# A change to a kernel

A Trainium2 kernel in Tile. Each change is traced through the code before it is run; then its result is given, and at the end why.

## The inputs

From the reference program:

~~~python
D_MODEL = 1024
BATCH = 1
SEQ = 1024
DEPTH = 1
N_MEM = 256
EPS = 1e-6
MIX_WIDTH = D_MODEL
ATTN_WIDTH = MIX_WIDTH // 2
ATTN_HEAD_DIM = 64
ATTN_Q_HEADS = ATTN_WIDTH // ATTN_HEAD_DIM
ATTN_KV_HEADS = ATTN_Q_HEADS // 4
ATTN_KV_WIDTH = ATTN_KV_HEADS * ATTN_HEAD_DIM
WINDOW = 128
BLOCK = 128
HGRN_WIDTH = MIX_WIDTH - ATTN_WIDTH
HGRN_VAL_DIM = 128
HGRN_HEADS = HGRN_WIDTH // HGRN_VAL_DIM
HGRN_KEY_DIM = 128
HGRN_FDIM = HGRN_HEADS * HGRN_KEY_DIM
CHUNK = 64
IN_SPLITS = (ATTN_WIDTH, ATTN_KV_WIDTH, ATTN_KV_WIDTH, HGRN_FDIM, HGRN_FDIM, HGRN_WIDTH, HGRN_WIDTH)
IN_PROJ_WIDTH = sum(IN_SPLITS)
CA_HEADS = 4
CA_HEAD_DIM = D_MODEL // CA_HEADS
CA_WIDTH = CA_HEADS * CA_HEAD_DIM
D_FF = 2816
CONV_WIDTH = 3
kernel_name = "hybrid_swa_sink_hgrn2_memxattn_convffn"
_first_inputs = setup_inputs
_narrow_inputs = setup_inputs
~~~

The reference program's inputs, by name, type and shape:

~~~text
x: float32 [1, 1024, 1024]
mem: float32 [1, 256, 1024]
mix_pre_norm: float32 [1, 1024]
w_in: float32 [1, 1024, 2816]
attn_sinks: float32 [1, 8]
hgrn_lb_logits: float32 [2, 512]
hgrn_out_norm: float32 [1, 128]
w_out: float32 [1, 1024, 1024]
mix_post_norm: float32 [1, 1024]
ca_pre_norm: float32 [1, 1024]
mem_norm: float32 [1, 1024]
ca_wq: float32 [1, 1024, 1024]
ca_wk: float32 [1, 1024, 1024]
ca_wv: float32 [1, 1024, 1024]
ca_wo: float32 [1, 1024, 1024]
ca_post_norm: float32 [1, 1024]
ffn_pre_norm: float32 [1, 1024]
ffn_w_up: float32 [1, 1024, 5632]
ffn_conv_w: float32 [1, 3, 5632]
ffn_conv_b: float32 [1, 5632]
ffn_w_down: float32 [1, 2816, 1024]
ffn_post_norm: float32 [1, 1024]
~~~

## The kernel

This version passes the check below. Parts that the changes do not touch are left out, as marked.

~~~python
from contextlib import ExitStack
import numpy as np
import concourse.bass as bass
import concourse.tile as tile
from concourse import mybir
from concourse._compat import with_exitstack
F32 = mybir.dt.float32
F32R = mybir.dt.float32r
U8 = mybir.dt.uint8
AF = mybir.ActivationFunctionType
ALU = mybir.AluOpType
AX = mybir.AxisListType
PSUM = bass.MemoryType.PSUM
DRAM = bass.MemoryType.DRAM
P = 128
T = 1024
D = 1024
NM = 256
NB = T // P
KD = D // P
DFF = 2816
NF = DFF // P
EPS = 1e-6
NEG = -1e30
LEVELS = (1, 2, 4, 8, 16)
SWA_WAIT = 3
LEV_WAIT = 2
C_QA, C_KA, C_VA, C_QH, C_FH, C_IH, C_GH = 0, 512, 640, 768, 1280, 1792, 2304
@with_exitstack
def tile_layer(ctx: ExitStack, tc: tile.TileContext, a: dict, out: bass.AP):
    nc = tc.nc
    pe, act, dve, pool, sp = nc.tensor, nc.scalar, nc.vector, nc.gpsimd, nc.sync
    cpool = ctx.enter_context(tc.tile_pool(name="cpool", bufs=1))
    up = ctx.enter_context(tc.tile_pool(name="up", bufs=44))
    hs = ctx.enter_context(tc.tile_pool(name="hs", bufs=3))
    hh = ctx.enter_context(tc.tile_pool(name="hh", bufs=3))
    st = ctx.enter_context(tc.tile_pool(name="st", bufs=4))
    pj_pool = ctx.enter_context(tc.tile_pool(name="pj", bufs=2, space=PSUM))
    sm_pool = ctx.enter_context(tc.tile_pool(name="sm", bufs=4, space=PSUM))
    dram = ctx.enter_context(tc.tile_pool(name="dram", bufs=1, space=DRAM))
    count = [0]
    def nm(s):
        count[0] += 1
        return f"{s}_{count[0]}"
    def U(s, shape=(P, 1024), dt=F32):
        return up.tile(list(shape), dt, tag="u", name=nm(s))
    def HS(s, shape=(P, 1024), dt=F32):
        return hs.tile(list(shape), dt, tag="hs", name=nm(s))
    def HH(s, shape=(P, 1024), dt=F32):
        return hh.tile(list(shape), dt, tag="hh", name=nm(s))
    def ST(s, n):
        return st.tile([P, n], F32, tag=f"{s}{n}", name=nm(s))
    def PJ(s, shape=(P, 1024)):
        return pj_pool.tile(list(shape), F32, tag="pj", name=nm(s))
    def SM(s, shape=(P, 512)):
        return sm_pool.tile(list(shape), F32, tag="sm", name=nm(s))
    def split(src, hi, lo, eng=dve):
        act.copy(hi, src)
        eng.tensor_tensor(lo, src, hi.bitcast(F32), op=ALU.subtract)
    def split_u(src, s, shape=(P, 1024), eng=dve):
        hi, lo = U(s + "h", shape, F32R), U(s + "l", shape, F32R)
        split(src, hi, lo, eng)
        return hi, lo
    def rstd(ss, n=1, eps=EPS):
        r = ST("rstd", n)
        pool.tensor_scalar(r, ss, eps, None, op0=ALU.add)
        pool.tensor_tensor(r, r, mhalf[:, :n], op=ALU.pow)
        return r
    def mean_sq(src, junk):
        ss = ST("ss", 1)
        act.activation(junk, src, AF.Square, scale=1.0 / 32, accum_out=ss)
        return ss
    def bcast_row(v, s, alloc):
        t = alloc(s)
        sp.dma_start(t, v.rearrange("(a n) -> a n", a=1).to_broadcast([P, D]))
        return t
    late = tc.keep_in_program_order
    ident = cpool.tile([P, P], F32, name="ident")
    dve.memset(ident, 0.0)
    pool.affine_select(out=ident, in_=ident, compare_op=ALU.not_equal, fill=1.0,
                       base=0, pattern=[[-1, P]], channel_multiplier=1)
    mhalf = cpool.tile([P, 8], F32, name="mhalf")
    dve.memset(mhalf, -0.5)
    def load_x(tb, alloc):
        t = alloc("x")
        sp.dma_start(t, a["x"][tb * P:(tb + 1) * P, :])
        return t
    def tok_norm(xt, wrow, h):
        r = rstd(mean_sq(xt, h if h is not xt else U("sq")))
        dve.scalar_tensor_tensor(h, xt, r[:, 0:1], wrow, op0=ALU.mult, op1=ALU.mult)
        return h
    def new_half(s):
        return [(U(s + "h", (P, 2, 512), F32R), U(s + "l", (P, 2, 512), F32R)) for _ in range(4)]
    def turn_block(h, dst, b):
        c = slice(b * P, (b + 1) * P)
        for g in range(2):
            ps = SM("tp", (P, 4, P))
            for i in range(4):
                ft = g * 4 + i
                pe.transpose(ps[:, i, :], h[:, ft * P:(ft + 1) * P], ident)
            for i in range(2):
                act.copy(dst[2 * g + i][0][:, :, c], ps[:, 2 * i:2 * i + 2, :])
            for i in range(2):
                hi, lo = dst[2 * g + i]
                dve.tensor_tensor(lo[:, :, c], ps[:, 2 * i:2 * i + 2, :], hi[:, :, c].bitcast(F32), op=ALU.subtract)
    w_in, w_out, w_up, w_dn = a["w_in"], a["w_out"], a["ffn_w_up"], a["ffn_w_down"]
    def cols(w, *cs):
        return ("cols", [(w, c, n) for c, n in cs])
    def rows(w, *rs):
        return ("rows", [(w, r, n) for r, n in rs])
# ... lines 111 to 127 left out
    def load_next():
# ... lines 129 to 147 left out
        loaded.append(t)
    def ahead(la, sa):
        while len(loaded) < min(taken[0] + la, cap[0]):
            load_next()
        while len(ready) < min(taken[0] + sa, cap[0]):
# ... lines 153 to 160 left out
            ready.append(t)
    def weight(la=3, sa=1):
        taken[0] += 1
        ahead(la, 0)
        ahead(0, sa)
        r = ready[taken[0] - 1]
        ready[taken[0] - 1] = None
        return r
    lanes = [[], []]
    def tick():
        for lane in lanes:
            if lane:
                try:
                    next(lane[0])
                except StopIteration:
                    lane.pop(0)
    def drain():
        while any(lanes):
            tick()
    def feat_part(ps, wp, hts, t0, n):
        whi, wlo = wp
        half, c = t0 // 512, t0 % 512
        m = 0
        for k in range(KD):
            hhi, hlo = hts[half][k // 2]
            for l, r in ((whi, hhi), (whi, hlo), (wlo, hhi)):
                pe.matmul(ps[:, t0:t0 + n], l[:, k, :], r[:, k % 2, c:c + n],
                          start=(m == 0), stop=(m == 23))
                m += 1
    def feat(ps, wp, hts):
        whi, wlo = wp
        for k in range(KD):
            for j, (l, sel) in enumerate(((whi, 0), (whi, 1), (wlo, 0))):
                for half in range(2):
                    pe.matmul(ps[:, half * 512:(half + 1) * 512], l[:, k, :],
                              hts[half][k // 2][sel][:, k % 2, :],
                              start=(k == 0 and j == 0), stop=(k == KD - 1 and j == 2))
            tick()
    def to_tokens(src, s):
        dst = U(s, (P, NB, P))
        ps = PJ("tt", (P, NB, P))
        for b in range(NB):
            pe.transpose(ps[:, b, :], src[:, b * P:(b + 1) * P], ident)
        act.copy(dst, ps)
        return dst
    def wide_block(ps, wp, hts, tb):
        half, c = tb // 4, (tb % 4) * P
        m = 0
        for k in range(KD):
            hhi, hlo = hts[half][k // 2]
            whi, wlo = wp[k // 4]
            for l, r in ((hhi, whi), (hhi, wlo), (hlo, whi)):
                pe.matmul(ps[:, tb % 4, :], l[:, k % 2, c:c + P], r[:, k % 4, :],
                          start=(m == 0), stop=(m == 23))
                m += 1
            if k % 4 == 3:
                tick()
# ... lines 218 to 225 left out
    ps_k = PJ("pk")
    va, vh0 = U("va", (P, NB, P)), U("vh", (P, NB, P))
    for tb in range(2):
        tok_norm(xs[tb], wrow, xs[tb])
    for q in range(4):
        if q == 0:
            first = [weight(2, 0)]
        for tb in (2 * q, 2 * q + 1):
            turn_block(xs[tb], hT[tb // 4], tb % 4)
        if q == 0:
            first.append(weight(3, 0))
        if q < 3:
            for tb in (2 * q + 2, 2 * q + 3):
                tok_norm(xs[tb], wrow, xs[tb])
        else:
            ahead(3, 1)
        feat_part(ps_k, first[0], hT, q * 256, 256)
        if q % 2 == 0:
            ps_v = PJ("pv", (P, 4, 256))
        for tb in (2 * q, 2 * q + 1):
            wide_block(ps_v, first[1], hT, tb)
        if q % 2 == 1:
            act.copy(va[:, 2 * q - 2:2 * q + 2, :], ps_v[:, :, :P])
            act.copy(vh0[:, 2 * q - 2:2 * q + 2, :], ps_v[:, :, P:])
    ka = U("ka")
    act.copy(ka, ps_k)
    pv1 = HH("pv1", (P, 2, P))
    par = cpool.tile([P, 192], F32, name="par")
    late(sp.dma_start(pv1[0:1, 0, :], a["hgrn_out_norm"].rearrange("(r n) -> r n", n=P)))
    late(sp.dma_start(pv1[1:9, 0, :], a["hgrn_lb_logits"].rearrange("l (r n) -> (l r) n", n=P)))
    late(sp.dma_start(pv1[9:53, 0, :], a["ffn_conv_b"].rearrange("(r n) -> r n", n=P)))
    late(sp.dma_start(pv1[53:97, 0, :], a["ffn_conv_w"][0].rearrange("(r n) -> r n", n=P)))
    late(sp.dma_start(pv1[0:44, 1, :], a["ffn_conv_w"][1].rearrange("(r n) -> r n", n=P)))
    late(sp.dma_start(pv1[44:88, 1, :], a["ffn_conv_w"][2].rearrange("(r n) -> r n", n=P)))
    pst = SM("pst")
    pe.transpose(pst[:, 0:97], pv1[:97, 0, :], ident[:97, :97])
    pe.transpose(pst[:, 97:185], pv1[:88, 1, :], ident[:88, :88])
    late(dve.tensor_copy(par[:, :185], pst[:, :185]))
    for i in range(3):
        c = 53 + 44 * i + NF
        dve.tensor_scalar(par[:, c + 1:c + NF], par[:, c + 1:c + NF], -1.0, None, op0=ALU.mult)
    onw = cpool.tile([P, 1], F32, name="onw")
    dve.tensor_scalar(onw, par[:, 0:1], float(P ** 0.5), None, op0=ALU.mult)
    def conv_b(j):
        return par[:, 9 + j:10 + j]
    def conv_w(i, j):
        c = 53 + 44 * i + j
        return par[:, c:c + 1]
    lbm = cpool.tile([P, 4], F32, name="lbm")
    lb = cpool.tile([P, 4], F32, name="lb")
    omlb = cpool.tile([P, 4], F32, name="omlb")
    ksc = cpool.tile([P, 4], F32, name="ksc")
    e0 = cpool.tile([P, 8], F32, name="e0")
    dve.tensor_tensor(lbm, par[:, 1:5], par[:, 5:9], op=ALU.max)
    dve.tensor_tensor(e0[:, 0:4], par[:, 1:5], lbm, op=ALU.subtract)
    dve.tensor_tensor(e0[:, 4:8], par[:, 5:9], lbm, op=ALU.subtract)
    act.activation(e0, e0, AF.Exp)
    dve.tensor_tensor(lbm, e0[:, 0:4], e0[:, 4:8], op=ALU.add)
    dve.reciprocal(lbm, lbm)
    dve.tensor_tensor(lb, e0[:, 0:4], lbm, op=ALU.mult)
    dve.tensor_tensor(omlb, e0[:, 4:8], lbm, op=ALU.mult)
    dve.tensor_scalar(ksc, omlb, float(P ** -0.5), None, op0=ALU.mult)
    sink = cpool.tile([P, 8], F32, name="sink")
    late(sp.dma_start(sink, a["attn_sinks"].rearrange("(a n) -> a n", a=1).to_broadcast([P, 8])))
    swam = cpool.tile([P, 2 * P], F32, name="swam")
    late(sp.dma_start(swam, a["swa_mask"]))
    lvm = cpool.tile([P, 6, 32], U8, name="lvm")
    lvf = HS("lvf", (P, 6, 32))
    late(sp.dma_start(lvf, a["lev_mask"]))
    late(dve.tensor_copy(lvm, lvf))
    AT = U("AT", (P, NB, P))
    late(pool.memset(AT, 0.0))
    Ad = cpool.tile([P, NB, 32], F32, name="Ad")
    late(pool.memset(Ad, 0.0))
    HEADS = (slice(0, 64), slice(64, P))
    def head_split(src, s):
        hi, lo = [U(s + "s", (P, 1024), F32R) for _ in range(2)], U(s + "l", (P, 1024), F32R)
        for h, r in enumerate(HEADS):
            act.copy(hi[h][r], src[r])
            dve.tensor_tensor(lo[r], src[r], hi[h][r].bitcast(F32), op=ALU.subtract)
        return hi, lo
    kah, kal = head_split(ka, "ka")
    for h, r in enumerate(HEADS):
        sp.dma_start(kah[h][HEADS[1 - h]].bitcast(F32), kah[h][r].bitcast(F32))
    def q_split(src):
        hi, lo = head_split(src, "qa")
        for h, r in enumerate(HEADS):
            sp.dma_start(hi[h][HEADS[1 - h]].bitcast(F32), lo[r].bitcast(F32))
        return hi
    mT = [None] * 8
    def swa(j, q):
        for g in range(2):
            s = [HS("s", (P, 2, 2, 2 * P)) for _ in range(2)]
            mx = ST("mx", 8)
            for i in range(2):
                pss = [SM("s", (P, 2, 2 * P)) for _ in range(2)]
                first = g == 0 and i == 0
                for b in range(2):
                    n = g * 4 + 2 * i + b
                    lo = P if n == 0 else 0
                    qc, kc = slice(n * P, (n + 1) * P), slice((n - 1) * P + lo, (n + 1) * P)
                    for h in range(2):
                        pe.matmul(pss[h][:, b, lo:], q[h][:, qc], kah[h][:, kc], start=True, stop=False)
                    for h, r in enumerate(HEADS):
                        pe.matmul(pss[h][:, b, lo:], q[h][r, qc], kal[r, kc], start=False, stop=True)
                if first:
                    pool.memset(s[i][:, 0, :, :P], NEG)
                for h in range(2):
                    if first:
                        parts = ((0, 1, P), (1, 2, 0))
                    else:
                        parts = ((0, 2, 0),)
                    for b0, b1, lo in parts:
                        dve.scalar_tensor_tensor(
                            s[i][:, b0:b1, h, lo:], pss[h][:, b0:b1, lo:], 0.125,
                            swam[:, lo:].rearrange("p (a k) -> p a k", a=1)
                            .to_broadcast([P, b1 - b0, 2 * P - lo]),
                            op0=ALU.mult, op1=ALU.add)
                yield
            for i in range(2):
                dve.tensor_reduce(mx[:, 4 * i:4 * i + 4], s[i], axis=AX.X, op=ALU.max)
            sk = sink[:, j:j + 5:4].rearrange("p (a k) -> p a k", a=1).to_broadcast([P, 4, 2])
            mx3 = mx.rearrange("p (a k) -> p a k", k=2)
            dve.tensor_tensor(mx3, mx3, sk, op=ALU.max)
            nmx = ST("nmx", 8)
            dve.tensor_scalar(nmx, mx, -1.0, None, op0=ALU.mult)
            es = ST("es", 8)
            dve.tensor_tensor(es.rearrange("p (a k) -> p a k", k=2), sk,
                              mx3, op=ALU.subtract)
            act.activation(es, es, AF.Exp)
            sm = ST("sum", 8)
            for b in range(4):
                for h in range(2):
                    c = 2 * b + h
                    t = s[b // 2][:, b % 2, h]
                    act.activation(t, t, AF.Exp, bias=nmx[:, c:c + 1], accum_out=sm[:, c:c + 1])
            dve.tensor_tensor(sm, sm, es, op=ALU.add)
            ri = ST("ri", 8)
            dve.reciprocal(ri, sm)
            for b in range(4):
                t = s[b // 2][:, b % 2]
                dve.tensor_tensor(t, t, ri[:, 2 * b:2 * b + 2].rearrange("p (a k) -> p a k", k=1)
                                   .to_broadcast([P, 2, 2 * P]), op=ALU.mult)
            for _ in range(SWA_WAIT):
                yield
            po = SM("po", (P, 4, P))
            for b in range(4):
                n = g * 4 + b
                kbs = (1,) if n == 0 else (0, 1)
                pt = SM("pt", (P, 2, 2, P))
                ptt = HS("ptt", (P, 2, 2, P))
                for h in range(2):
                    for kb in kbs:
                        pe.transpose(pt[:, h, kb, :], s[b // 2][:, b % 2, h, kb * P:(kb + 1) * P], ident)
                act.copy(ptt[:, :, kbs[0]:, :], pt[:, :, kbs[0]:, :])
                yield
                for h in range(2):
                    r = slice(64 * h, 64 * h + 64)
                    for kb in kbs:
                        pe.matmul(po[r, b, :], va[:, n - 1 + kb, r], ptt[:, h, kb, :],
                                  start=(kb == kbs[0]), stop=(kb == 1))
            act.copy(mT[j][:, g * 512:(g + 1) * 512], po)
    def hgrn(j, f, qP, kS, v):
        Tt = HH("Tt")
        def v3(t, h):
            return t.rearrange("p (n w h) -> p n w h", w=2, h=h)
        for li, h in enumerate((0,) + LEVELS):
            ps = SM("lv", (P, NB, 32))
            for c in range(NB):
# ... lines 395 to 409 left out
        ps = SM("lv", (P, NB, 32))
# ... lines 411 to 418 left out
        for _ in range(LEV_WAIT):
            yield
        ps = SM("lv", (P, NB, 64))
# ... lines 422 to 426 left out
        for _ in range(LEV_WAIT):
            yield
        S = HH("S", (P, NB, P))
# ... lines 430 to 469 left out
        for _ in range(2):
# ... lines 471 to 479 left out
    def merge(qP, kS, tot, Tt, off, h):
        n = T // h
        src = tot[:, off:off + n] if tot is Tt else tot
        t2 = src.rearrange("p (n w) -> p n w", w=2)
        q4 = qP.rearrange("p (n w h) -> p n w h", w=2, h=h)
        k4 = kS.rearrange("p (n w h) -> p n w h", w=2, h=h)
        bc = [P, n // 2, h]
        dve.tensor_tensor(k4[:, :, 0, :], k4[:, :, 0, :], t2[:, :, 1:2].to_broadcast(bc), op=ALU.mult)
        dve.tensor_tensor(q4[:, :, 1, :], q4[:, :, 1, :], t2[:, :, 0:1].to_broadcast(bc), op=ALU.mult)
        noff = off + n if tot is Tt else 0
        dve.tensor_tensor(Tt[:, noff:noff + n // 2], t2[:, :, 0], t2[:, :, 1], op=ALU.mult)
        return Tt, noff
    ms = []
    def mem_load():
        for i in range(2):
            t = HS("mem")
            sp.dma_start(t, a["mem"][i * P:(i + 1) * P, :])
            ms.append(t)
        wrow = bcast_row(a["mem_norm"], "wmem", HS)
        for t in ms:
            tok_norm(t, wrow, t)
# ... lines 501 to 503 left out
        for _ in range(6):
# ... lines 505 to 519 left out
        ps = PJ("pqa")
# ... lines 521 to 544 left out
        ps = PJ("pg")
# ... lines 546 to 549 left out
        ps = PJ("pq")
# ... lines 551 to 554 left out
        ps = PJ("pf")
# ... lines 556 to 559 left out
        act.activation(kS, ps, AF.Sigmoid, scale=-1.0)
# ... lines 561 to 563 left out
    cvd = dram.tile([4, P, 2, NM], F32, name="cvd")
# ... lines 565 to 594 left out
    def tok_mm(ps, lhs, rhs):
        for k in range(KD):
            lhi, llo = lhs[k]
            rhi, rlo = rhs[k]
            for j, (l, r) in enumerate(((lhi, rhi), (lhi, rlo), (llo, rhi))):
                for ch in range(2):
                    pe.matmul(ps[:, ch * 512:(ch + 1) * 512], l, r[:, ch * 512:(ch + 1) * 512],
                              start=(k == 0 and j == 0), stop=(k == KD - 1 and j == 2))
    def post(src, wrow, xt, alloc):
        y = alloc("y")
        r = rstd(mean_sq(src, y))
        dve.tensor_tensor(y, src, wrow, op=ALU.mult)
        dve.scalar_tensor_tensor(y, y, r[:, 0:1], xt, op0=ALU.mult, op1=ALU.add)
        return y
    w_post = bcast_row(a["mix_post_norm"], "wpost", HS)
    w_pre = bcast_row(a["ca_pre_norm"], "wpre", HH)
    x1d = dram.tile([NB, P, D], F32, name="x1d")
    hT = []
    def out_split(tb):
        mh, ml = U("mh", (P, KD, P), F32R), U("ml", (P, KD, P), F32R)
        for k in range(KD):
            split(mT[k][:, tb * P:(tb + 1) * P], mh[:, k, :], ml[:, k, :])
        return [(mh[:, k, :], ml[:, k, :]) for k in range(KD)]
    def out_mm(m):
        ps = PJ("po")
        tok_mm(ps, m, wo)
        return ps
    def out_post(tb, ps):
        xt = load_x(tb, HH)
        x1 = post(ps, w_post, xt, HS)
        sp.dma_start(x1d[tb], x1)
        tok_norm(x1, w_pre, xt)
        if tb % 4 == 0:
            hT.append(new_half("hT2"))
        turn_block(xt, hT[tb // 4], tb % 4)
    pend, ms = None, [out_split(0), out_split(1)]
    for tb in range(NB):
        ps = out_mm(ms.pop(0))
# ... lines 633 to 640 left out
    VW = []
    def cv_split(h):
        t = HH("cv", (P, 2, NM))
        sp.dma_start(t, cvd[h])
        return split_u(t, "cv", (P, 2, NM))
    def vw_prep(h):
        return cv_split(h), [weight(3, 2) for _ in range(2)]
    PT = [[] for _ in range(4)]
    qT = [None] * KD
    def query(i):
        w, ps = weight(), PJ("cq")
        feat(ps, w, hT)
        qT[i] = split_u(ps, "cq")
    w2 = [weight(3, 2), weight(3, 1)]
    ps2 = [PJ("cq"), PJ("cq")]
    for half in range(2):
# ... lines 657 to 662 left out
    def scores(h):
        kh, kl = split_u(ckT[h // 2][:, (h % 2) * 2:(h % 2) * 2 + 2, :], "ck", (P, 2, NM))
        p = [HH("p", (P, 4, NM)) for _ in range(2)]
        for t2 in range(4):
            ps = SM("sc", (P, 2, NM))
            for i in range(2):
                c = slice((2 * t2 + i) * P, (2 * t2 + i + 1) * P)
                m = 0
                for d in range(2):
                    qh, ql = qT[2 * h + d]
                    for l, r in ((qh, kh), (qh, kl), (ql, kh)):
                        pe.matmul(ps[:, i, :], l[:, c], r[:, d, :], start=(m == 0), stop=(m == 5))
                        m += 1
                yield
            mx = ST("cmx", 2)
            dve.tensor_reduce(mx, ps, axis=AX.X, op=ALU.max)
            dve.tensor_scalar(mx, mx, -1.0 / 16, None, op0=ALU.mult)
            sm = ST("csum", 2)
            pt = p[t2 // 2][:, (t2 % 2) * 2:(t2 % 2) * 2 + 2, :]
            for i in range(2):
                act.activation(pt[:, i, :], ps[:, i, :], AF.Exp, scale=1.0 / 16, bias=mx[:, i:i + 1],
                               accum_out=sm[:, i:i + 1])
            ri = ST("cri", 2)
            dve.reciprocal(ri, sm)
            dve.tensor_tensor(pt, pt, ri.rearrange("p (a k) -> p a k", k=1).to_broadcast([P, 2, NM]),
                              op=ALU.mult)
        for _ in range(3):
            yield
        for half in range(2):
            hi, lo = U("pth", (P, 2, 512), F32R), U("ptl", (P, 2, 512), F32R)
            for mt in range(2):
                ps = SM("tp")
                for b in range(4):
                    pe.transpose(ps[:, b * P:(b + 1) * P], p[half][:, b, mt * P:(mt + 1) * P], ident)
                split(ps, hi[:, mt, :], lo[:, mt, :])
                yield
            PT[h].append((hi, lo))
    for h in range(3):
        lanes[0].append(scores(h))
        query(2 * h + 2)
        if h == 2:
            cv0 = cv_split(0)
            ahead(4, 3)
        query(2 * h + 3)
    lanes[0].append(scores(3))
    cur = cv0, [weight(3, 2) for _ in range(2)]
    for h in range(4):
        (vh, vl), wr = cur
        for mt in range(2):
            ps = PJ("vw")
            for d in range(2):
                for j, (l, r) in enumerate(((vh, wr[d][0]), (vh, wr[d][1]), (vl, wr[d][0]))):
                    for ch in range(2):
                        pe.matmul(ps[:, ch * 512:(ch + 1) * 512], l[:, d, mt * P:(mt + 1) * P],
                                  r[:, ch * 512:(ch + 1) * 512],
                                  start=(d == 0 and j == 0), stop=(d == 1 and j == 2))
                tick()
            VW.append(split_u(ps, "VW"))
            if mt == 0 and h < 3:
                cur = vw_prep(h + 1)
    drain()
    w_post = bcast_row(a["ca_post_norm"], "wpost", HS)
    w_pre = bcast_row(a["ffn_pre_norm"], "wpre", HH)
    x2d = dram.tile([NB, P, D], F32, name="x2d")
    gd = dram.tile([NF, P, T], F32, name="gd")
    hR = []
    def att_mm(tb):
        ps = PJ("co")
        c = slice((tb % 4) * P, (tb % 4 + 1) * P)
        tok_mm(ps, [(PT[h][tb // 4][0][:, mt, c], PT[h][tb // 4][1][:, mt, c])
                    for h in range(4) for mt in range(2)], VW)
        return ps
    def att_norm(tb, ps, filler=()):
        xt = HH("x1")
        sp.dma_start(xt, x1d[tb])
        x2 = post(ps, w_post, xt, HS)
        sp.dma_start(x2d[tb], x2)
        for f in filler:
            f()
        tok_norm(x2, w_pre, xt)
        return xt
    def att_turn(tb, h):
        if tb % 4 == 0:
            hR.append([U("hR", (P, 2, 512)) for _ in range(4)])
        c = slice((tb % 4) * P, (tb % 4 + 1) * P)
        for g in range(2):
            pt = SM("tp", (P, 4, P))
            for i in range(4):
                ft = g * 4 + i
                pe.transpose(pt[:, i, :], h[:, ft * P:(ft + 1) * P], ident)
            for i in range(2):
                act.copy(hR[tb // 4][2 * g + i][:, :, c], pt[:, 2 * i:2 * i + 2, :])
    raws, pw = {}, {}
    def up_src(j, half):
        c = P * j + (DFF if half else 0)
        return w_up[:, c:c + P].rearrange("(k p) n -> p k n", p=P)
    def up_load(j):
        if j < NF:
            raws[j] = [U("w", (P, KD, P)) for _ in range(2)]
            for half in range(2):
                sp.dma_start(raws[j][half], up_src(j, half))
    def wprep(j, n):
        if j >= NF:
            return
        ga, va_ = raws[j][:2]
        a1, a2, v1, v2 = ga[:, :4], ga[:, 4:], va_[:, :4], va_[:, 4:]
        if n == 5:
            raws[j].append(U("s", (P, 2, 4, P)))
            dve.tensor_tensor(raws[j][2][:, 0], v1, v2, op=ALU.add)
        elif n == 6:
            dve.tensor_tensor(raws[j][2][:, 1], raws[j][2][:, 0], a1, op=ALU.add)
        elif n == 3:
            dve.tensor_tensor(a2, a2, raws[j][2][:, 1], op=ALU.add)
        elif n == 7:
            dve.tensor_tensor(v1, v1, a1, op=ALU.add)
        wsplit(j, n, a1 if n == 1 else a2 if n in (2, 3) else v2 if n == 4 else v1 if n == 7
               else raws[j][2][:, n - 5])
    def wsplit(j, n, src):
        t = U("w", (P, 2, 4, P), F32R)
        split(src, t[:, 0], t[:, 1])
        pw[j, n] = t[:, 0], t[:, 1]
    tq = {}
    full, early_c, late_c = slice(0, 512), slice(0, 384), slice(384, 512)
    def rsplit(n, src, c=full):
        if n not in tq:
            tq[n] = [[U("th", (P, 2, 512), F32R) for _ in range(2)],
                     [U("tl", (P, 2, 512), F32R) for _ in range(2)]]
        for i in range(2):
            split(src[i][:, :, c], tq[n][0][i][:, :, c], tq[n][1][i][:, :, c])
    def t1(c):
        for x, y in zip(hR[0][:2], hR[1][:2]):
            dve.tensor_tensor(x[:, :, c], x[:, :, c], y[:, :, c], op=ALU.subtract)
        rsplit(5, hR[0][:2], c)
    def t3():
        for y, z in zip(hR[1][:2], hR[1][2:]):
            dve.tensor_tensor(y, z, y, op=ALU.subtract)
        rsplit(7, hR[1][:2])
    def t2():
        for x, z in zip(hR[0][:2], hR[1][2:]):
            dve.scalar_tensor_tensor(x, x, -1.0, z, op0=ALU.mult, op1=ALU.subtract)
        rsplit(6, hR[0][:2])
    def t4():
        for x, z in zip(hR[0][:2], hR[0][2:]):
            dve.scalar_tensor_tensor(x, x, -1.0, z, op0=ALU.mult, op1=ALU.subtract)
        rsplit(4, hR[0][:2])
    def run(ps, lhs, rhs, start, stop):
        (wh, wl), (th, tl) = lhs, rhs
        m, last = 0, 3 * len(wh) - 1
        for k in range(len(wh)):
            for l, r in ((wh, th), (wh, tl), (wl, th)):
                pe.matmul(ps, l[k], r[k // 2][:, k % 2, :], start=start and m == 0,
                          stop=stop and m == last, skip_group_check=True)
                m += 1
    def prod(ps, j, n, start, stop):
        run(ps, [[t[:, k, :] for k in range(4)] for t in pw.pop((j, n))], tq[n], start, stop)
    def plain(ps, w, half):
        p = (1, 2) if half == 0 else (0, 3)
        run(ps, [[t[:, k, :] for k in range(KD)] for t in w],
            [tq[p[0]][i] + tq[p[1]][i] for i in range(2)], True, True)
    def conv(u, j, c):
        act.activation(c, u, AF.Identity, scale=conv_w(2, j), bias=conv_b(j))
        dve.scalar_tensor_tensor(c[:, 1:], u[:, :T - 1], conv_w(1, j), c[:, 1:],
                                 op0=ALU.mult, op1=ALU.add)
        dve.scalar_tensor_tensor(c[:, 2:], u[:, :T - 2], conv_w(0, j), c[:, 2:],
                                 op0=ALU.mult, op1=ALU.add)
    def gate(u, j):
        g = HS("c")
        conv(u, j, g)
        act.activation(g, g, AF.Gelu_apprx_tanh)
        return g
    def value(u, j, g):
        c = HH("c")
        conv(u, NF + j, c)
        dve.tensor_tensor(c, g, c, op=ALU.mult)
        sp.dma_start(gd[j], c)
    class Pair:
        def __init__(self, j, x=None, z=None):
            self.j = j
            if x is None:
                xz = PJ("xz", (P, 2, 512))
                x, z = xz[:, 0], xz[:, 1]
            self.x, self.z = x, z
            self.ug = HS("ug")
        def q1(self):
            prod(self.x, self.j, 1, True, True)
            act.copy(self.ug[:, :512], self.x)
        def q2(self):
            y = SM("y")
            prod(y, self.j, 2, True, True)
            dve.tensor_tensor(self.ug[:, :512], y, self.ug[:, :512], op=ALU.add)
        def q5(self):
            self.uv = HH("uv")
            prod(self.z, self.j, 5, True, True)
            act.copy(self.uv[:, 512:], self.z)
        def q6(self):
            prod(self.x, self.j, 6, False, True)
            act.copy(self.ug[:, 512:], self.x)
        def q3(self):
            prod(self.z, self.j, 3, False, True)
            dve.tensor_tensor(self.ug[:, 512:], self.z, self.ug[:, 512:], op=ALU.add)
        def q7(self):
            prod(self.x, self.j, 7, False, True)
            dve.tensor_tensor(self.uv[:, 512:], self.x, self.uv[:, 512:], op=ALU.add)
        def q4(self):
            prod(self.x, self.j, 4, False, True)
            act.copy(self.uv[:, :512], self.x)
    pend = None
    for tb in range(NB):
        ps = att_mm(tb)
        if pend is not None:
            att_turn(pend[0], att_norm(*pend))
        if tb < 2:
            t = U("w", (P, KD, P))
            sp.dma_start(t, up_src(0, tb))
            raws[0, tb] = t
        elif tb < 4:
            pw[0, tb - 2] = split_u(raws.pop((0, tb - 2)), "w", (P, KD, P))
        if tb == 5:
            rsplit(1, hR[0][:2])
# ... lines 882 to 885 left out
    up_load(2)
    ug, uv = PJ("ug"), PJ("uv")
    plain(ug[:, :512], pw[0, 0], 0)
    plain(uv[:, :512], pw[0, 1], 0)
    c0 = early_c
    h = att_norm(*pend, filler=[lambda: rsplit(0, hR[1][:2], c0), lambda: rsplit(3, hR[1][2:], c0)])
    wprep(1, 1)
    wprep(1, 2)
    cur = Pair(1, SM("x"), SM("z"))
    cur.q1()
    att_turn(NB - 1, h)
    t1(c0)
    rsplit(0, hR[1][:2], late_c)
    rsplit(3, hR[1][2:], late_c)
# ... lines 900 to 902 left out
    t1(late_c)
    wprep(1, 5)
    plain(uv[:, 512:], pw[0, 1], 1)
    t2()
    wprep(1, 6)
    tq[0] = pw[0, 0] = pw[0, 1] = None
    cur.q5()
    value(uv, 0, g)
    cur.q6()
    t3()
    wprep(1, 3)
    wprep(1, 7)
    cur.q3()
    wprep(2, 1)
    wprep(1, 4)
    t4()
    cur.q7()
    wprep(2, 5)
    g = gate(cur.ug, 1)
    wprep(2, 2)
    wprep(2, 6)
    up_load(3)
    for j in range(2, NF):
        prev, cur = cur, Pair(j)
        cur.q1()
        wprep(j, 3)
        wprep(j, 7)
        cur.q5()
        wprep(j + 1, 1)
        wprep(j, 4)
        up_load(j + 2)
        cur.q2()
        wprep(j + 1, 5)
        wprep(j + 1, 2)
        cur.q6()
        wprep(j + 1, 6)
        prev.q4()
        value(prev.uv, j - 1, g)
        if j < NF - 1:
            cur.q3()
            cur.q7()
            g = gate(cur.ug, j)
    w_fpost = bcast_row(a["ffn_post_norm"], "wfp", U)
    chunks = [(0, 1)] + [tuple(range(c, c + 4)) for c in range(2, NF, 4)]
    dn = {}
    def dn_prep(j):
        g, w = HS("g"), HH("wd")
        sp.dma_start(w, w_dn[j * P:(j + 1) * P, :])
        sp.dma_start(g, gd[j])
        dn[j] = split_u(g, "g"), split_u(w, "wd")
    yacc = [None] * NB
    def finish(tb, yw, ss, xt):
        r = ST("rstd", 1)
        pool.tensor_scalar(r, ss[:, 0:1], ss[:, 1:2], EPS, op0=ALU.add, op1=ALU.add)
        pool.tensor_tensor(r, r, mhalf[:, :1], op=ALU.pow)
        for ch in range(2):
            c = slice(ch * 512, (ch + 1) * 512)
            dve.scalar_tensor_tensor(yw[:, c], yw[:, c], r[:, 0:1], xt[:, c], op0=ALU.mult, op1=ALU.add)
            sp.dma_start(out[tb * P:(tb + 1) * P, c], yw[:, c])
    def down(n, js):
        last, fin = n == len(chunks) - 1, None
        junk = U("junk") if last else None
        nxt = [] if last else list(chunks[n + 1])
        for tb in range(NB):
            if yacc[tb] is None:
                yacc[tb] = U("yacc")
            if last:
                xt, yw, ss = HH("x2"), HS("yw"), ST("ss", 2)
                sp.dma_start(xt, x2d[tb])
            if tb % 2 == 1 and nxt:
                dn_prep(nxt.pop(0))
            for ch in range(2):
                c = slice(ch * 512, (ch + 1) * 512)
                ps = SM("dn")
                m = 0
                for j in js:
                    (ghi, glo), (whi, wlo) = dn[j]
                    for l, r in ((ghi, whi), (ghi, wlo), (glo, whi)):
                        pe.matmul(ps, l[:, tb * P:(tb + 1) * P], r[:, c],
                                  start=(m == 0), stop=(m == 3 * len(js) - 1))
                        m += 1
                y = yacc[tb][:, c]
                if n == 0:
                    act.copy(y, ps)
                else:
                    dve.tensor_tensor(y, ps, y, op=ALU.add)
                if last:
                    act.activation(junk[:, c], y, AF.Square, scale=1.0 / 32, accum_out=ss[:, ch:ch + 1])
                    dve.tensor_tensor(yw[:, c], y, w_fpost[:, c], op=ALU.mult)
            if last:
                if fin is not None:
                    finish(*fin)
                fin = (tb, yw, ss, xt)
            yield
        if last:
            finish(*fin)
        for j in js:
            dn[j] = None
    for j in chunks[0]:
        dn_prep(j)
    first = down(0, chunks[0])
    cur.q3()
    next(first)
    cur.q7()
    g = gate(cur.ug, NF - 1)
    next(first)
    cur.q4()
    next(first)
    value(cur.uv, NF - 1, g)
    for _ in first:
        pass
    for n, js in list(enumerate(chunks))[1:]:
        for _ in down(n, js):
            pass
_INS = ['x', 'mem', 'mix_pre_norm', 'w_in', 'attn_sinks', 'hgrn_lb_logits', 'hgrn_out_norm',
        'w_out', 'mix_post_norm', 'ca_pre_norm', 'mem_norm', 'ca_wq', 'ca_wk', 'ca_wv', 'ca_wo',
        'ca_post_norm', 'ffn_pre_norm', 'ffn_w_up', 'ffn_conv_w', 'ffn_conv_b', 'ffn_w_down',
        'ffn_post_norm']
def _constants():
    q = np.arange(P)[:, None]
    k = np.arange(2 * P)[None, :]
    d = q + P - k
    swa = np.where((d >= 0) & (d < P), 0.0, NEG).astype(np.float32)
    s = (np.arange(P) % 32)[:, None, None]
    t = np.arange(32)[None, None, :]
    lev = [s == t] + [(s // h + 1 == t // h) & (t // h % 2 == 1) for h in LEVELS]
    lev = np.concatenate(lev, axis=1).astype(np.float32)
    return {"swa_mask": swa, "lev_mask": np.ascontiguousarray(lev)}
def kernel(**inputs):
    import concourse.bacc as _bacc
    from concourse.bass_utils import run_bass_kernel_spmd as _run
    nc = _bacc.Bacc("TRN2", target_bir_lowering=False, num_devices=1)
    arrays, args = {}, {}
    data = {}
    for name in _INS:
        v = np.asarray(inputs[name])
        data[name] = v if name == 'hgrn_lb_logits' else v[0]
    data.update(_constants())
    for name, v in data.items():
        v = np.ascontiguousarray(v)
        arrays[f"in_{name}"] = v
        args[name] = nc.dram_tensor(f"in_{name}", v.shape, mybir.dt.from_np(v.dtype),
                                    kind="ExternalInput").ap()
    out = nc.dram_tensor("out_0", (T, D), F32, kind="ExternalOutput").ap()
    with tile.TileContext(nc) as tc:
        tile_layer(tc, args, out)
    r = _run(nc, [arrays], core_ids=[0])
    return r.results[0]["out_0"].reshape(1, T, D)
~~~

## The check

Each version is built for the chip and then run in the instruction-level simulator with its race detector on. The run must end, and the outputs must be finite and agree with the reference within bounds. A version can fail by a data race, a semaphore race, a deadlock, NaN or inf, wrong values, a read of memory that it has not written, or a refusal by the build. The simulator fills memory that was never written with NaN and refuses most reads of bytes that still belong to an earlier tile. Tile gives a tile its slot at its first write; tiles of one tag take their slots in the order in which the code first writes them, while other ready work may be reordered; a deadlock over slots is found when the kernel is built. The race detector takes semaphore waits and drains, with what follows from them, as order. Queue order serves between TensorE's matmuls and transposes, except in the row-tile case below; on another engine it does not order a compute instruction's write after an earlier compute instruction's read, whatever the distance. It also counts as data races, when nothing orders them, two engines on one PSUM bank and 32-partition quadrant, reads included; two matmuls from different row tiles of one tiling mode into one bank and quadrant; and two Pool instructions in which different Q7 cores both read or both write the same 16 partitions, the cores being counted from each operand's start partition. A wait on an engine's compute instruction covers its earlier compute instructions. Most reads of SBUF or PSUM bytes last written under another tensor's name are refused, padding included.

## Change 1, to the kernel above

~~~diff
--- before.py
+++ after.py
@@ -33,7 +33,7 @@
     cpool = ctx.enter_context(tc.tile_pool(name="cpool", bufs=1))
     up = ctx.enter_context(tc.tile_pool(name="up", bufs=44))
     hs = ctx.enter_context(tc.tile_pool(name="hs", bufs=3))
-    hh = ctx.enter_context(tc.tile_pool(name="hh", bufs=3))
+    hh = ctx.enter_context(tc.tile_pool(name="hh", bufs=4))
     st = ctx.enter_context(tc.tile_pool(name="st", bufs=4))
     pj_pool = ctx.enter_context(tc.tile_pool(name="pj", bufs=2, space=PSUM))
     sm_pool = ctx.enter_context(tc.tile_pool(name="sm", bufs=4, space=PSUM))
@@ -287,7 +287,8 @@
     dve.tensor_scalar(ksc, omlb, float(P ** -0.5), None, op0=ALU.mult)
     sink = cpool.tile([P, 8], F32, name="sink")
     late(sp.dma_start(sink, a["attn_sinks"].rearrange("(a n) -> a n", a=1).to_broadcast([P, 8])))
-    swam = cpool.tile([P, 2 * P], F32, name="swam")
+    cst = HH("cst")
+    swam = cst[:, :2 * P]
     late(sp.dma_start(swam, a["swa_mask"]))
     lvm = cpool.tile([P, 6, 32], U8, name="lvm")
     lvf = HS("lvf", (P, 6, 32))
@@ -295,20 +296,23 @@
     late(dve.tensor_copy(lvm, lvf))
     AT = U("AT", (P, NB, P))
     late(pool.memset(AT, 0.0))
-    Ad = cpool.tile([P, NB, 32], F32, name="Ad")
+    Ad = cst[:, 2 * P:4 * P].rearrange("p (n t) -> p n t", t=32)
     late(pool.memset(Ad, 0.0))
     HEADS = (slice(0, 64), slice(64, P))
-    def head_split(src, s):
-        hi, lo = [U(s + "s", (P, 1024), F32R) for _ in range(2)], U(s + "l", (P, 1024), F32R)
+    def head_split(src, s, lo):
+        hi = [U(s + "s", (P, 1024), F32R) for _ in range(2)]
         for h, r in enumerate(HEADS):
             act.copy(hi[h][r], src[r])
-            dve.tensor_tensor(lo[r], src[r], hi[h][r].bitcast(F32), op=ALU.subtract)
-        return hi, lo
-    kah, kal = head_split(ka, "ka")
-    for h, r in enumerate(HEADS):
-        sp.dma_start(kah[h][HEADS[1 - h]].bitcast(F32), kah[h][r].bitcast(F32))
+            dve.tensor_tensor(lo[h][r], src[r], hi[h][r].bitcast(F32), op=ALU.subtract)
+        return hi
+    kal = [U("kal", (P, 1024), F32R) for _ in range(2)]
+    kah = head_split(ka, "ka", kal)
+    for t in (kah, kal):
+        for h, r in enumerate(HEADS):
+            sp.dma_start(t[h][HEADS[1 - h]].bitcast(F32), t[h][r].bitcast(F32))
     def q_split(src):
-        hi, lo = head_split(src, "qa")
+        lo = U("qal", (P, 1024), F32R)
+        hi = head_split(src, "qa", [lo, lo])
         for h, r in enumerate(HEADS):
             sp.dma_start(hi[h][HEADS[1 - h]].bitcast(F32), lo[r].bitcast(F32))
         return hi
@@ -326,8 +330,7 @@
                     qc, kc = slice(n * P, (n + 1) * P), slice((n - 1) * P + lo, (n + 1) * P)
                     for h in range(2):
                         pe.matmul(pss[h][:, b, lo:], q[h][:, qc], kah[h][:, kc], start=True, stop=False)
-                    for h, r in enumerate(HEADS):
-                        pe.matmul(pss[h][:, b, lo:], q[h][r, qc], kal[r, kc], start=False, stop=True)
+                        pe.matmul(pss[h][:, b, lo:], q[h][:, qc], kal[h][:, kc], start=False, stop=True)
                 if first:
                     pool.memset(s[i][:, 0, :, :P], NEG)
                 for h in range(2):
@@ -724,7 +727,8 @@
     w_post = bcast_row(a["ca_post_norm"], "wpost", HS)
     w_pre = bcast_row(a["ffn_pre_norm"], "wpre", HH)
     x2d = dram.tile([NB, P, D], F32, name="x2d")
-    gd = dram.tile([NF, P, T], F32, name="gd")
+    gd = dram.tile([8, NF // 2, P, 512], F32, name="gd")
+    wsd = dram.tile([8, NF // 2, P, 512], F32, name="wsd")
     hR = []
     def att_mm(tb):
         ps = PJ("co")
@@ -834,7 +838,42 @@
         c = HH("c")
         conv(u, NF + j, c)
         dve.tensor_tensor(c, g, c, op=ALU.mult)
-        sp.dma_start(gd[j], c)
+        rows_out(j, c)
+    held = {}
+    def rows_out(j, c):
+        m = j // 2
+        if j % 2 == 0:
+            t = U("gt", (P, 2, 512))
+            dve.tensor_tensor(t[:, 0], c[:, :512], c[:, 512:], op=ALU.subtract)
+            sp.dma_start(gd[1, m], c[:, :512])
+            sp.dma_start(gd[5, m], t[:, 0])
+            held[m] = c, t
+        else:
+            c0, t = held.pop(m)
+            t4 = U("gt", (P, 512))
+            dve.scalar_tensor_tensor(t[:, 1], t[:, 0], -1.0, c[:, 512:], op0=ALU.mult, op1=ALU.subtract)
+            dve.tensor_tensor(c0[:, 512:], c[:, 512:], c0[:, 512:], op=ALU.subtract)
+            dve.scalar_tensor_tensor(t4, t[:, 1], -1.0, c[:, :512], op0=ALU.mult, op1=ALU.subtract)
+            sp.dma_start(gd[2, m], c[:, :512])
+            sp.dma_start(gd[3, m], c[:, 512:])
+            sp.dma_start(gd[6, m], t[:, 1])
+            sp.dma_start(gd[7, m], c0[:, 512:])
+            sp.dma_start(gd[4, m], t4)
+    def dn_src(k, half, m):
+        r = (2 * m + k) * P
+        return w_dn[r:r + P, half * 512:half * 512 + 512]
+    def dn_sums(m):
+        t = U("ws", (P, 2, 512))
+        pool.dma_start(t[:, 0], dn_src(0, 1, m))
+        pool.dma_start(t[:, 1], dn_src(0, 0, m))
+        pool.dma_start(t[:, 0], dn_src(1, 1, m), accum_op=ALU.add)
+        pool.dma_start(t[:, 1], dn_src(0, 1, m), accum_op=ALU.add)
+        pool.dma_start(wsd[5, m], t[:, 0])
+        pool.dma_start(wsd[7, m], t[:, 1])
+        pool.dma_start(t[:, 0], dn_src(0, 0, m), accum_op=ALU.add)
+        pool.dma_start(wsd[6, m], t[:, 0])
+        pool.dma_start(t[:, 0], dn_src(1, 0, m), accum_op=ALU.add)
+        pool.dma_start(wsd[3, m], t[:, 0])
     class Pair:
         def __init__(self, j, x=None, z=None):
             self.j = j
@@ -924,6 +963,10 @@
     up_load(3)
     for j in range(2, NF):
         prev, cur = cur, Pair(j)
+        if j % 2 == 0:
+            dn_sums(j // 2 - 1)
+            if j == NF - 2:
+                dn_sums(j // 2)
         cur.q1()
         wprep(j, 3)
         wprep(j, 7)
@@ -942,78 +985,120 @@
             cur.q3()
             cur.q7()
             g = gate(cur.ug, j)
-    w_fpost = bcast_row(a["ffn_post_norm"], "wfp", U)
-    chunks = [(0, 1)] + [tuple(range(c, c + 4)) for c in range(2, NF, 4)]
-    dn = {}
-    def dn_prep(j):
-        g, w = HS("g"), HH("wd")
-        sp.dma_start(w, w_dn[j * P:(j + 1) * P, :])
-        sp.dma_start(g, gd[j])
-        dn[j] = split_u(g, "g"), split_u(w, "wd")
+    NM2 = NF // 2
+    PASSES = (1, 5, 6, 3, 7, 2, 4)
+    steps = [(n, m) for n in PASSES for m in range(NM2)]
+    dn_raw, dn_op = [], []
+    def dn_load():
+        n, m = steps[len(dn_raw)]
+        t = U("dn", (P, 2, 512))
+        sp.dma_start(t[:, 1], {1: dn_src(0, 0, m), 2: dn_src(1, 0, m), 4: dn_src(1, 1, m)}.get(n, wsd[n, m]))
+        sp.dma_start(t[:, 0], gd[n, m])
+        dn_raw.append(t)
+    def dn_ahead(i, la, sa):
+        while len(dn_raw) < min(i + la, len(steps)):
+            dn_load()
+        while len(dn_op) < min(i + sa, len(steps)):
+            k = len(dn_op)
+            dn_op.append(split_u(dn_raw[k], "dn", (P, 2, 512)))
+            dn_raw[k] = None
+    def dn_mm(ps, i, b, start, stop):
+        hi, lo = dn_op[i]
+        c = slice(b * P, b * P + P)
+        for k, (l, r) in enumerate(((hi, hi), (hi, lo), (lo, hi))):
+            pe.matmul(ps, l[:, 0, c], r[:, 1, :], start=start and k == 0, stop=stop and k == 2,
+                      skip_group_check=True)
+    bank_a, bank_b = [], []
     yacc = [None] * NB
-    def finish(tb, yw, ss, xt):
+    n1, n2 = slice(0, 512), slice(512, 1024)
+    fins = {}
+    def fin_half(tb, src, ch):
+        if tb not in fins:
+            fins[tb] = HH("x2"), HS("yw"), ST("ss", 2)
+            sp.dma_start(fins[tb][0], x2d[tb])
+        xt, yw, ss = fins[tb]
+        c = (n1, n2)[ch]
+        act.activation(junk[:, c], src, AF.Square, scale=1.0 / 32, accum_out=ss[:, ch:ch + 1])
+        dve.tensor_tensor(yw[:, c], src, w_fpost[:, c], op=ALU.mult)
+    def finish(tb):
+        xt, yw, ss = fins.pop(tb)
         r = ST("rstd", 1)
         pool.tensor_scalar(r, ss[:, 0:1], ss[:, 1:2], EPS, op0=ALU.add, op1=ALU.add)
         pool.tensor_tensor(r, r, mhalf[:, :1], op=ALU.pow)
-        for ch in range(2):
-            c = slice(ch * 512, (ch + 1) * 512)
+        for c in (n1, n2):
             dve.scalar_tensor_tensor(yw[:, c], yw[:, c], r[:, 0:1], xt[:, c], op0=ALU.mult, op1=ALU.add)
             sp.dma_start(out[tb * P:(tb + 1) * P, c], yw[:, c])
-    def down(n, js):
-        last, fin = n == len(chunks) - 1, None
-        junk = U("junk") if last else None
-        nxt = [] if last else list(chunks[n + 1])
-        for tb in range(NB):
-            if yacc[tb] is None:
-                yacc[tb] = U("yacc")
-            if last:
-                xt, yw, ss = HH("x2"), HS("yw"), ST("ss", 2)
-                sp.dma_start(xt, x2d[tb])
-            if tb % 2 == 1 and nxt:
-                dn_prep(nxt.pop(0))
-            for ch in range(2):
-                c = slice(ch * 512, (ch + 1) * 512)
-                ps = SM("dn")
-                m = 0
-                for j in js:
-                    (ghi, glo), (whi, wlo) = dn[j]
-                    for l, r in ((ghi, whi), (ghi, wlo), (glo, whi)):
-                        pe.matmul(ps, l[:, tb * P:(tb + 1) * P], r[:, c],
-                                  start=(m == 0), stop=(m == 3 * len(js) - 1))
-                        m += 1
-                y = yacc[tb][:, c]
-                if n == 0:
-                    act.copy(y, ps)
-                else:
-                    dve.tensor_tensor(y, ps, y, op=ALU.add)
-                if last:
-                    act.activation(junk[:, c], y, AF.Square, scale=1.0 / 32, accum_out=ss[:, ch:ch + 1])
-                    dve.tensor_tensor(yw[:, c], y, w_fpost[:, c], op=ALU.mult)
-            if last:
-                if fin is not None:
-                    finish(*fin)
-                fin = (tb, yw, ss, xt)
+    def drain_pass(n, b, ps):
+        tb = b if n in (1, 2, 4) else b + 4
+        if n == 1 or n == 5:
+            yacc[tb] = yacc[tb] or U("yacc")
+            act.copy(yacc[tb][:, n1 if n == 1 else n2], ps)
+        elif n == 6:
+            act.copy(yacc[tb][:, n1], ps)
+        elif n != 4:
+            y = yacc[tb][:, n2 if n == 7 else n1]
+            dve.tensor_tensor(y, ps, y, op=ALU.add)
+        if n == 4:
+            fin_half(tb, ps, 1)
+            finish(tb)
+    later = []
+    def down():
+        for p, n in enumerate(PASSES[:-1]):
+            if n == 1:
+                bank_a.extend(SM("dn") for _ in range(4))
+            elif n == 5:
+                for _ in range(2):
+                    t = PJ("dn", (P, 2, 512))
+                    bank_b.extend((t[:, 0], t[:, 1]))
+            elif n == 2:
+                for i in range(2):
+                    t = PJ("dn", (P, 2, 512))
+                    bank_b[2 * i:2 * i + 2] = [t[:, 0], t[:, 1]]
+            bank = (bank_a, bank_b)[p % 2]
+            for m in range(NM2):
+                i = p * NM2 + m
+                more = max(0, min(11, (i - 3 * NM2) // 2))
+                dn_ahead(i, 5 + more, 2 + more)
+                for b in range(4):
+                    dn_mm(bank[b], i, b, n in (1, 5, 2) and m == 0, m == NM2 - 1)
+                dn_op[i] = None
+                if later and m % 2 == 1:
+                    later.pop(0)()
+                yield
+            for b in range(4):
+                drain_pass(n, b, bank[b])
+            if n == 7:
+                for tb in range(4, NB):
+                    later.append(lambda tb=tb: (fin_half(tb, yacc[tb][:, n1], 0),
+                                                fin_half(tb, yacc[tb][:, n2], 1), finish(tb)))
+        base = 6 * NM2
+        for b in range(4):
+            fin_half(b, yacc[b][:, n1], 0)
+            for m in range(NM2):
+                dn_ahead(base + m, NM2, NM2)
+                dn_mm(bank_a[b], base + m, b, False, m == NM2 - 1)
+                if b == 3:
+                    dn_op[base + m] = None
+            drain_pass(4, b, bank_a[b])
             yield
-        if last:
-            finish(*fin)
-        for j in js:
-            dn[j] = None
-    for j in chunks[0]:
-        dn_prep(j)
-    first = down(0, chunks[0])
+    steps_of = down()
+    def go(n):
+        for _ in range(n):
+            next(steps_of, None)
+    dn_ahead(0, 4, 2)
     cur.q3()
-    next(first)
+    go(1)
     cur.q7()
     g = gate(cur.ug, NF - 1)
-    next(first)
+    go(2)
     cur.q4()
-    next(first)
+    go(1)
     value(cur.uv, NF - 1, g)
-    for _ in first:
+    w_fpost = bcast_row(a["ffn_post_norm"], "wfp", U)
+    dve.tensor_scalar(w_fpost[:, n2], w_fpost[:, n2], -1.0, None, op0=ALU.mult)
+    junk = U("junk")
+    for _ in steps_of:
         pass
-    for n, js in list(enumerate(chunks))[1:]:
-        for _ in down(n, js):
-            pass
 _INS = ['x', 'mem', 'mix_pre_norm', 'w_in', 'attn_sinks', 'hgrn_lb_logits', 'hgrn_out_norm',
         'w_out', 'mix_post_norm', 'ca_pre_norm', 'mem_norm', 'ca_wq', 'ca_wk', 'ca_wv', 'ca_wo',
         'ca_post_norm', 'ffn_pre_norm', 'ffn_w_up', 'ffn_conv_w', 'ffn_conv_b', 'ffn_w_down',
~~~

### Trace

1. Hunks, in order.
 - `hh` goes from 3 to 4 buffers.
 - `swam` and `Ad` become views of one `hh` tile, `cst`.
 - `kal` becomes two full tiles (tag `u`), copied across head halves by DMA; `q_split` passes `[lo, lo]`.
 - In `swa`, the K=64 matmuls become K=128.
 - `gd` is `[8, 11, P, 512]`; `wsd` is new with the same shape.
 - `value` calls `rows_out`, with new `gt` tiles. `dn_sums` uses Pool DMAs, some with `accum_op`, and a `ws` tile.
 - The loop over `j` calls `dn_sums`.
 - The down projection becomes seven passes over `sm` and `pj` banks. `yacc`, `fins` and `later` are reorganised, and `w_fpost[:, n2]` is negated.

2. Space, in bytes per partition. `up` 44*4096 = 180224, `hs` 12288, `hh` 16384: 208896. Printed `cpool` tiles padded to 32: ident 512, mhalf 32, par 768, seven small tiles 224, lvm 192: 1728. `st`: printed tags rstd1, ss1, ss2, mx8, nmx8, es8, sum8, ri8, cmx2, csum2, cri2, four buffers of 32 each: 1408. Total 212032, against about 208 KiB. It fits by about 800; an unseen rstd4 tag would take 128. The net change is only 4096 - 2048. Other unseen small tiles cannot be counted.

3. `cst`. `swam = cst[:, :2 * P]` is filled by DMA (256 columns). `Ad` is columns 256 to 512 as 8 x 32, fully covered by `pool.memset(Ad, 0.0)`. Does any printed read go outside? `swam[:, lo:]` stays in 0..256. Both writes carry the name `cst`. While it lives it occupies one `hh` slot, leaving the three that existed before. The accesses to `Ad` inside `hgrn` are left out.

4. `kal`. `head_split(ka, "ka", kal)` writes `kal[h][r]`, and the DMA loop over `(kah, kal)` fills the other half, so all 128 partitions are written before use. `q[h]` holds q_hi on its own half and q_lo on the other. `kah[h]` gives (hi+lo)·k_hi and `kal[h]` gives (hi+lo)·k_lo, which is more exact than before. For block 0, `kc` is 0..128 and `lo` = 128, so widths match. Each head has its own bank, and b=0's group ends before b=1 starts. Row tiles vanish, so no row-tile collision arises. For `q_split`, `[lo, lo]` with rows r covers both halves. The phase needs one more `u` slot; a full count is impossible because `hgrn` and the head loop are partly left out.

5. Algebra of the operands. Call G^T blocks A11, A12 (first tokens; even and odd dff) and A21, A22. From `rows_out`: gd1=A11, gd5=A11-A21, gd6=-(A11-A21+A22), gd7=A22-A21, gd4=A11-A21+A22-A12, gd2=A12, gd3=A22. From `dn_sums`: wsd5=W12+W22, wsd7=W11+W12, wsd6=W11+W12+W22, wsd3=the sum of all four. Pass 1 uses W11, 2 uses W21, 4 uses W22.
 - P1+P2 = C11.
 - P1+P6+P7 = -A11W12-(A11-A21+A22)W22; adding P4 gives -C12.
 - P1+P6+P5 = (A21-A22)W11-A22W12-A22W22; adding P3 gives A21W11+A22W21 = C21.
 - P1+P6+P7+P5 = -A21W12-A22W22 = -C22.

 The right half is negative, and `w_fpost[:, n2]` times -1.0 restores it; the square does not notice the sign.

6. Do the drains realise those sums? Banks alternate: passes 1, 6, 7, 4 on `bank_a`; 5, 3, 2 on `bank_b`. `start` holds only for n in (1, 5, 2) at m=0. Pass 1 copies P1 to yacc[0..3] n1; 5 copies P5 to yacc[4..7] n2; 6 copies P1+P6 to their n1; 3 adds P5+P3 there; 7 adds P1+P6+P7 to n2; 2 adds P2 to yacc[0..3] n1; 4 reads `bank_a` directly. All four outputs match step 5. `yacc[tb] or U("yacc")` only ever tests None. The n2 half of yacc[0..3] is never read.

7. PSUM. `bank_a` takes all four `sm` slots; the last earlier `sm` use is `q2`'s `y`, issued within the loop. `bank_b` is first written at step 11, after `cur.q4`, since only four `go` steps precede `value`. For n=2 new `pj` tiles come after pass 3's drain. Each accumulator is one full bank. The Trainium skill allows a synchronised read of a partial sum mid-group, and a matmul without `first_mm` adds where the bit is set; pass 1 or 5 set it. In `fin_half` ScalarE and VectorE read one bank: a collision if concurrent, but they are instructions on one tile, which Tile serialises by bank.

8. `u` slots in the FFN loop. `tq[1..7]` hold 28. Before `prev.q4`, `pw` holds (j-1,4), (j,3), (j,7), (j,4) and four of j+1: 8. `raws[j+1]` has 3 and `raws[j+2]` 2: 41. A held `gt` makes 42. After `q4` an odd row has t and t4: 28+7+5+2 = 42. At an even loop start, `ws` gives 28+5+5+1+1 = 40. None exceeds 44. At the earlier t4() about 38 are live.

9. `u` slots in the tail. For i≥55, `more` = 11: 13 operand pairs are 26, three raw tiles, eight yacc, w_fpost, junk: 39. The last pass holds 11 pairs, 22. `hh` in the loop: held c0, uv(j-1), uv(j), c(j-1) are exactly four, which the extra buffer supplies. The next uv waits only on releases earlier in program order.

10. `rows_out` hazards. `gd[1, m]` reads c0's left half; the odd visit rewrites only c0's right half, read earlier by the t[:, 0] subtraction. Tile records that WAR. t[:, 0] is not overwritten while its DMA runs. m=10 completes with value 21, after `go` has loaded at most gd[1,0..7], all written in the loop.

11. `dn_sums`. Could an accumulate lose a write? The Trainium skill says an accumulating DMA must wait for the earlier DMA's semaphore, even on one queue, and that accumulate belongs to GpSimd. Here every accumulate overlaps its predecessor's t[:, 0] or t[:, 1], so WAW and WAR through the same tile yield Tile waits: W12, then +W22, store 5, then +W11, store 6, +W21, store 3. dtype is F32 throughout, with no cast. m runs 0..9 at j=2..20 and m=10 at j=20, so every wsd[n, m] read has been written.

12. Finishing. `later` holds four closures, popped at m=1,3,5,7 of pass 2. `junk` and `w_fpost` are bound before the remaining steps. Each `fins` entry is popped at once for tb≥4, and per b in pass 4. Every out row is written once.

13. Nothing printed breaks. The riskiest new access is the accumulate chain in `dn_sums`, closed by `accum_op=ALU.add` on the same tile slice as its predecessor. Residual risk lies in the unseen `u` count for the first phase (a slot deadlock) and in the thin SBUF margin. The forecast is a pass.

Verdict before the run: it passes the check (chance of passing: 73 in 100).

### Result

The version passed the check.

## Why change 1 passed

A near version deadlocked:

~~~text
DeadlockException: Deadlock detected!
Tile c_1056_7813 (needed by I-7814, InstActivation from kernel.py::826) is waiting for a slot of tag 'hh' of pool 'hh' (bufs=3); all of that tag's slots are held by c_1020_7600, uv_1019_7586, uv_1046_7737.
If the tiles on a line above must be live at the same time, raise bufs= for their tag or give some of them another tag.
  line 1131, in kernel: with tile.TileContext(nc) as tc:
~~~

From that version to this one:

~~~diff
--- before.py
+++ after.py
@@ -34,5 +34,5 @@
     up = ctx.enter_context(tc.tile_pool(name="up", bufs=44))
     hs = ctx.enter_context(tc.tile_pool(name="hs", bufs=3))
-    hh = ctx.enter_context(tc.tile_pool(name="hh", bufs=3))
+    hh = ctx.enter_context(tc.tile_pool(name="hh", bufs=4))
     st = ctx.enter_context(tc.tile_pool(name="st", bufs=4))
     pj_pool = ctx.enter_context(tc.tile_pool(name="pj", bufs=2, space=PSUM))
@@ -288,5 +288,6 @@
     sink = cpool.tile([P, 8], F32, name="sink")
     late(sp.dma_start(sink, a["attn_sinks"].rearrange("(a n) -> a n", a=1).to_broadcast([P, 8])))
-    swam = cpool.tile([P, 2 * P], F32, name="swam")
+    cst = HH("cst")
+    swam = cst[:, :2 * P]
     late(sp.dma_start(swam, a["swa_mask"]))
     lvm = cpool.tile([P, 6, 32], U8, name="lvm")
@@ -296,5 +297,5 @@
     AT = U("AT", (P, NB, P))
     late(pool.memset(AT, 0.0))
-    Ad = cpool.tile([P, NB, 32], F32, name="Ad")
+    Ad = cst[:, 2 * P:4 * P].rearrange("p (n t) -> p n t", t=32)
     late(pool.memset(Ad, 0.0))
     HEADS = (slice(0, 64), slice(64, P))
~~~

The riskiest place was the slot count of tag `hh` in the feed-forward loop, and `hh = ctx.enter_context(tc.tile_pool(name="hh", bufs=4))` keeps it right. `rows_out` stores `held[m] = c, t` on an even row and pops it on the next odd row, so c of the even row outlives its own `value`. When the odd row's `value(prev.uv, j - 1, g)` asks for its c, `cur.q5()` has already written the next `uv`, and `prev.uv` is still to be read by `conv`. Four tiles must therefore be live at once.

With three slots the near version's build named exactly that set: `c_1056_7813` waits while `c_1020_7600`, `uv_1019_7586` and `uv_1046_7737` hold every slot. The consecutive numbers 1019 and 1020 fit `cur.q5()` followed by `value(uv, 0, g)`. The waiter is then row 1's c in the trip j = 2, at `conv`'s `act.activation`.

The fourth buffer costs 4096 bytes. Moving `swam` and `Ad` into `cst` returns 2048. By the trace's sum, keeping both in `cpool` would give 214080 against about 208 KiB, likely too much (not run). The deciding rule, that a tile waits for a free slot of its tag, comes from the message.

On a chip. No chip run of this version is shown, and a pass in the simulator leaves that open.

The trace in hindsight. The forecast was right. Step 9 decided it: "held c0, uv(j-1), uv(j), c(j-1) are exactly four" is the set in the near version's message.

Step 10 is false in "all written in the loop": gd[1, 0] is written before it, by `value(uv, 0, g)`; gd[1, 1..7] come from the loop.

Step 8's peaks of 42 leave out the `ws` tile, which may still be live; with it the count is 43, still under 44.

Steps 2, 3 and 4 left open the unseen `st` tags, the accesses to `Ad` in the left-out part of `hgrn`, and the `u` count of the first phase. The pass settles these for the build and the simulator.

To carry over. When a change keeps a tile alive across loop trips, as `held` does with c, count the live tiles of its tag at the next first write, including the following trip's tile already written, and compare with `bufs`. Then check that the added buffer still fits in SBUF.
